# A change to a kernel

A Trainium2 kernel in raw Bass. Each change is traced through the code before it is run; then its result is given, and at the end why.

## The inputs

From the reference program:

~~~python
D_MODEL = 1024
BATCH = 1
SEQ = 512
DEPTH = 2
N_MIXERS = 2
HEAD_DIM = 64
A_Q_HEADS = 12
A_KV_HEADS = 4
A_GROUP = A_Q_HEADS // A_KV_HEADS
WINDOW = 128
BLOCK = 128
SPAN = BLOCK + 2 * WINDOW
B_HEADS = 12
GRID_W = 64
NB_ROWS_MAX = 8
NB_COLS = 16
MEM_HEADS = 4
MEM_LEN = 256
N_BUCKETS = 32
MAX_DISTANCE = 128
D_FF = -(-8 * D_MODEL // (3 * 256)) * 256
RMS_EPS = 1e-6
A_IN = (A_Q_HEADS + 2 * A_KV_HEADS + MEM_HEADS) * HEAD_DIM
B_IN = (3 * B_HEADS + MEM_HEADS) * HEAD_DIM
MIX_WIDTH = (A_Q_HEADS + MEM_HEADS) * HEAD_DIM
NEG = -1e30
DEPTH_2 = 1
CHUNK = 64
RWKV_HEAD_DIM = 64
RWKV_WIDTH = D_MODEL
RWKV_HEADS = RWKV_WIDTH // RWKV_HEAD_DIM
CONV_WIDTH = D_MODEL
CONV_KERNEL = 31
DECAY_LORA = D_MODEL // 16
A_LORA = D_MODEL // 16
V_LORA = D_MODEL // 32
G_LORA = D_MODEL // 8
D_FF_2 = -(-8 * D_MODEL // (3 * 256)) * 256
N_IN_COLS = 3 * RWKV_WIDTH + 2 * CONV_WIDTH + 2 * D_MODEL
LN_EPS = 1e-5
GN_EPS = 64e-5
_drawn_inputs = setup_inputs
def setup_inputs(seed=0):
    out = dict(first_inputs(seed))
    for name, value in second_inputs(seed + 1).items():
        if name != "x":
            out[name + "_2"] = value
    return out
def setup_inputs(seed=0):
    import zlib
    import numpy as np
    out = dict(_drawn_inputs(seed))
    spreads = {}
    factors = {'sink_a': 8.0,
     'post_ffn_norm_2': 3.04,
     'decay_w1_2': 3.373,
     'decay_w2_2': 3.676,
     'gn_w_2': 4.063,
     'gn_b_2': 48.262,
     'conv_b_2': 8.0,
     'conv_ln_b_2': 36.916,
     'conv_ln_w_2': 5.798}
    for name, (base, spread) in spreads.items():
        noise = np.random.default_rng([zlib.crc32(name.encode()), seed]).standard_normal(out[name].shape)
        drawn = base * np.exp(spread * noise) if base else spread * noise
        out[name] = __import__('jax').numpy.asarray(drawn.astype(out[name].dtype))
    for name, factor in factors.items():
        out[name] = (out[name] * factor).astype(out[name].dtype)
    return out
~~~

## The kernel

This version passes the check below. Parts that the changes do not touch are left out, as marked.

~~~python
import numpy as np
import concourse.bass as bass
from concourse import mybir
from contextlib import ExitStack
P = 128
D = 1024
KD = D // P
TOK = 512
NT = TOK // P
HD = 64
HEADS = 12
MEM = 256
# ... lines 13 to 15 left out
RH = D // HD
C = 64
NC = TOK // C
# ... lines 19 to 32 left out
        "k_k_2", "k_a_2", "r_k_2", "gn_w_2", "gn_b_2", "conv_b_2", "conv_ln_w_2", "conv_ln_b_2"]
V0 = {}
for _i, _n in enumerate(VECS):
# ... lines 36 to 41 stand in the diff
    half = np.arange(P) // HD
    c["head_ones"] = (half[:, None] == half[None, :]).astype(np.float32)
    rel = np.arange(-255, 257)
    n = -rel
    half, exact = 16, 8
# ... lines 47 to 67 left out
    levels = []
    for z in (1, 2, 4, 8, 16, 32):
# ... lines 70 to 86 stand in the diff
class Linear:
    def __init__(self, name, version, per_group):
        self.name, self.version, self.per_group = name, version, per_group
        self.panels = []
def build(nc, t, out, scratch):
# ... lines 92 to 95 left out
    with ctx:
# ... lines 97 to 100 left out
        sg = Signals()
        base = 16512
        cursor = [base]
        def at(name, shape, offset, dt=f32):
            return nc.alloc_sbuf_tensor_at(name, shape, dt, offset=offset)
        def take(name, shape, dt=f32):
            n = 4 * int(np.prod(shape[1:]))
            o = cursor[0]
            cursor[0] = o + (n + 31) // 32 * 32
# ... lines 110 to 116 stand in the diff
        ones_col = take("ones_col", [P, 8])
        eps = take("eps", [P, 8])
# ... lines 119 to 132 left out
        cursor[0] = o + 8192
        x_off = cursor[0]
# ... lines 135 to 140 stand in the diff
        for i in range(2):
            w_hi.append(at(f"w_hi{2 + i}", [P, KD, P], spare + 8192 * i, f32r))
            w_lo.append(at(f"w_lo{2 + i}", [P, KD, P], spare + 8192 * i + 4096, f32r))
        h_off = cursor[0]
# ... lines 145 to 148 left out
        big = cursor[0]
        unit = 16384
# ... lines 151 to 176 left out
        vec_rows = at("vec_rows", [P, 4, P], big + unit + 8192)
        memT = at("memT", [P, KD, MEM], big + 2 * unit)
        mem_sq = at("mem_sq", [P, KD, MEM], big + 2 * unit + 8192)
        mem_hi = [at("mem_hi0", [P, KD, MEM], big + 57344, f32r), at("mem_hi1", [P, KD, MEM], big + 49152, f32r)]
        mem_lo = [at("mem_lo0", [P, KD, MEM], big + 65536, f32r), at("mem_lo1", [P, KD, MEM], big + unit, f32r)]
        u_r, u_k, u_v, u_w, u_kk, u_b = (at(f"u_{n}", [P, KD, TOK], big + i * unit)
                                         for i, n in enumerate(("r", "k", "v", "w", "kk", "b")))
        x_hi = at("x_hi", [P, KD, TOK], big, f32r)
        x_lo = at("x_lo", [P, KD, TOK], big + unit, f32r)
        m_hi = at("m_hi", [P, KD, TOK], big, f32r)
# ... lines 187 to 198 stand in the diff
        y_rstd = at("y_rstd", [P, 64], big + 98304 + 512)
        pick = [at("pick0", [P, 8, HD], big + 98304 + 768, f32r), at("pick1", [P, 8, HD], o_mem + 4096, f32r)]
# ... lines 201 to 209 left out
        end = max(ro, ffo + 8192, so + 12288 + 3072 + 2048, big + 98304 + 768 + 2048)
        assert end <= nc.sbuf_usable_end, (end, nc.sbuf_usable_end)
        ps = ctx.enter_context(nc.psum_tensor("ps", [P, 8, 512], f32))
# ... lines 213 to 223 left out
        def cols(w, c0):
# ... lines 225 to 288 left out
        L = {}
# ... lines 290 to 305 left out
        used, hi_done, lo_done = sg["panel_used"], sg["w_hi_ready"], sg["w_lo_ready"]
# ... lines 307 to 359 left out
        def turned_parts(u, i):
            rows = [m for _, m, _ in u["v"]]
# ... lines 362 to 373 left out
        block = ctx.enter_context(nc.Block())
# ... lines 375 to 380 left out
        def oldest_first(slots_of):
            taken, slots = {}, []
            for p in range(len(panels)):
                for i in slots_of(p):
                    taken.setdefault(i, p - 0.5 if p >= 8 else i - 8)
                slot = min(slots_of(p), key=lambda i: taken[i])
# ... lines 387 to 397 left out
        for p, pan in enumerate(panels):
            count[raw_slot[p]] += 80 if pan.by_side else 32 if pan.split else 16
# ... lines 400 to 466 stand in the diff
        total, outs = 0, [0] * 8
        for m, product in enumerate(products):
# ... lines 469 to 474 left out
        bank_out = [sg[f"bank_out{i}"] for i in range(8)]
        def bank_clear(eng, bank):
            eng.wait_ge(bank_out[bank], outs[bank])
        def side(block):
            return slice(64 * block, 64 * block + 64)
        def written(eng, product, part=0):
            eng.wait_ge(sg["product_done"], done_at[product, part])
        def half_out(eng, kind, i, part=0):
            m = product_at[(kind, i)]
            if part in parts_of((kind, i)):
                eng.wait_ge(bank_out[2 * slot_of(m) + part], out_at[(kind, i), part])
# ... lines 486 to 491 stand in the diff
            name = VECS[i]
            cnt = VECS.count(name)
            if name == "r_k_2":
                rows = t[name][0].rearrange("(c e) n -> c (e n)", e=2)
            else:
                a = t[name] if len(t[name].shape) == 2 else t[name][0]
                rows = a.rearrange("v (c p) -> (v c) p", p=P)
# ... lines 499 to 557 left out
        def scale_by_decay(dve, c):
            d, inv = ps[:, decay_bank(c), :], ps[:, decay_bank(c) + 1, :]
            by_chunk = d.rearrange("p (n t) -> p n t", t=C)
            kk = u_kk[:, c, :].rearrange("p (n t) -> p n t", t=C)
# ... lines 562 to 568 left out
        def _(sp):
# ... lines 570 to 572 left out
            for p, pan in enumerate(panels):
                if p == 2:
                    sp.wait_ge(sg["rows_clear"], 1)
                    for dst, src in vec_loads[FIRST_LOADS:]:
                        sp.dma_start(dst, src).then_inc(sg["rest_loaded"], 16)
                    for dst, name in ((hot_s, "bucket_hot"), (table_s, "t5_table"), (oow_s, "out_of_window")):
                        sp.dma_start(dst[:, :], t[name]).then_inc(sg["bucket_loaded"], 16)
                if p == 4:
                    sp.dma_start(x_in[:, :, :], t["x"][0].rearrange("(n p) d -> p n d", p=P)).then_inc(sg["x_loaded"], 16)
                    for name, dst in (("head_ones", head_ones[:, :]), ("chunk_masks", masks[:, :, :])):
# ... lines 583 to 591 stand in the diff
                    product_out(sp, "x", NC - 1)
                    for c in range(KD):
                        sp.dma_start(u_kk[:, c, :], scratch["z"][c]).then_inc(sg[f"merge_in{c // 2}"], 16)
                    product_out(sp, "ys", NC - 1)
                    for c in range(KD):
                        sp.dma_start(u_w[:, c, :], scratch["z"][KD + c]).then_inc(sg[f"merge_in{c // 2}"], 16)
                    sp.dma_start(x_res[:, :, :], scratch["x"]).then_inc(sg["x_in_again"], 16)
                if raw_before[p] is not None:
                    sp.wait_ge(lo_done, raw_before[p] + 1)
# ... lines 601 to 659 left out
        def _(pool):
# ... lines 661 to 771 left out
            split_lo(L["rwkv_out"].p0 + 2)
            pool.wait_ge(sg["w_sig"], KD)
# ... lines 774 to 791 stand in the diff
                nc.gpsimd.tensor_scalar(u_v[:, c, :], u_v[:, c, :], vec("gn_b_2", c), None, ALU.add
                                        ).then_inc(sg["bonus_ready"], 1)
            pool.wait_ge(sg["bonus_ready"], KD)
            for c in range(1, KD):
                pool.wait_ge(sg["y_scaled"], c + 1)
                nc.gpsimd.tensor_tensor(u_r[:, c, :], u_r[:, c, :], u_v[:, c, :], ALU.add).then_inc(sg["y_bonus"], 1)
# ... lines 798 to 814 left out
        def _(act):
# ... lines 816 to 818 left out
            def link(ins):
                own[0] += 1
                ins.then_inc(sg["act_own"], 1)
                act.wait_ge(sg["act_own"], own[0])
# ... lines 823 to 1233 left out
            for m, (kind, i) in enumerate(products):
                slot = slot_of(m)
                for part in parts_of((kind, i)):
                    bank = 2 * slot + part
                    product = (kind, i)
# ... lines 1239 to 1246 left out
                    if kind == "sums":
                        written(act, product, part)
                        k = 16 * i + 8 * part
                        nc.scalar.activation(y_var[:, k:k + 8], ps[:, bank, 0:8], ACT.Copy).then_inc(bank_out[bank], 1)
# ... lines 1251 to 1256 left out
                        product_out(act, "bonus", 3)
                        rows_high(bank, 2 * part, 2 + part)
# ... lines 1259 to 1288 stand in the diff
            act.wait_ge(sg["y_rows"], 1)
            rows_high(Y_ROW_BANK, 3, 4)
            for c in range(KD):
                act.wait_ge(sg["t_ready"], n["t"] + c + 1)
                nc.scalar.activation(h_hi[:, c, :], u_r[:, c, :], ACT.Copy).then_inc(hh, 1)
# ... lines 1294 to 1304 left out
            for c, b in groups("rwkv_out"):
# ... lines 1306 to 1315 left out
        def _(dve):
            n = {"rms": 0, "spread": 0, "hid": 0, "step": 0, "post": 0, "gate": 0, "pre": 0, "scaled": 0}
            own = [0]
            def link(ins):
                own[0] += 1
                ins.then_inc(sg["dve_own"], 1)
                dve.wait_ge(sg["dve_own"], own[0])
# ... lines 1323 to 1727 left out
            def kk_inverse(p):
                norm, inv = head_stat[:, p % 2, 0, :], head_stat[:, p % 2, 1, :]
# ... lines 1730 to 1769 left out
            for row in (rows_hi, rows_lo):
                nc.vector.tensor_scalar(row[:, :], u_r[:, 0, :], 0.0, None, ALU.mult).then_inc(sg["head_rows_clear"], 1)
# ... lines 1772 to 1774 left out
            def heads(bank):
                return ps[:, bank, :].rearrange("p (h n) -> p h n", n=C)
# ... lines 1777 to 1814 stand in the diff
                        nc.vector.tensor_tensor(rows_lo[0:16, c0:c1], ps[0:16, bank, c0:c1],
                                                rows_hi[0:16, c0:c1].bitcast(f32), ALU.subtract).then_inc(bank_out[bank], 1)
                    elif kind == "bonus":
                        written(dve, product, part)
                        v = u_v[:, 2 * i + part, :]
                        nc.vector.tensor_tensor(v, v, ps[:, bank, :], ALU.mult).then_inc(bank_out[bank], 1)
# ... lines 1821 to 1900 left out
        def _(pe):
# ... lines 1902 to 2186 left out
                def turn(c):
                    freed(pe, l.g0 + c)
                    if V_FIRST[name] + c == 2:
                        pe.wait_ge(sg["x_new"], KD)
                    if V_FIRST[name] + c >= 2:
                        pe.wait_ge(sg["v_placed"], V_FIRST[name] + c - 1)
                    bank = 4 + 2 * (c % 2)
                    for w, (w0, m) in enumerate(V_WINDOWS[name]):
                        last = nc.tensor.transpose(ps[0:m, bank + w // 4, (w % 4) * P:(w % 4 + 1) * P],
                                                   v_chunk[c % 2][:, w0:w0 + m], ident[:, :])
                    last.then_inc(sg["v_turned"], 1)
# ... lines 2198 to 2313 left out
            def beside(i):
# ... lines 2315 to 2343 left out
            def tokens(j, cb):
                return slice((2 * j + cb) * C, (2 * j + cb + 1) * C)
            def spread_of_heads(c, bank):
                two = pick[c // 4][:, 2 * (c % 4):2 * (c % 4) + 2, :].rearrange("p e n -> p (e n)")
                nc.tensor.matmul(ps[:, bank, :], two, rows_hi[:, :], start=True, stop=False)
                return nc.tensor.matmul(ps[:, bank, :], two, rows_lo[:, :], start=False, stop=True)
            for m, (kind, i) in enumerate(products):
                slot = slot_of(m)
                banks = (2 * slot, 2 * slot + 1)
# ... lines 2353 to 2379 stand in the diff
                        half_out(pe, "ys", i - 1, 1)
                    for column in range(4):
# ... lines 2382 to 2388 stand in the diff
                elif kind == "u":
# ... lines 2390 to 2451 stand in the diff
                                             u_r[side(e), c, i * C:(i + 1) * C], start=(c == 0), stop=False)
                    product_out(pe, "u", i)
# ... lines 2454 to 2456 left out
                        last = nc.tensor.matmul(ps[side(e), banks[0], c * C:(c + 1) * C], wk["uv"][:, j % 2, cb, h, :],
                                                wk["mrbk"][:, j % 2, cb, h, :], start=False, stop=(c == KD - 1))
                    last.then_inc(sg["product_done"], 1)
# ... lines 2460 to 2463 left out
                            last = nc.tensor.matmul(ps[side(e), banks[1], c * C:(c + 1) * C], wk["bk"][:, cb, h, :],
                                                    wk["uv"][:, j % 2, cb, h, :], start=True, stop=True)
# ... lines 2466 to 2565 left out
    for name, shape in (("tvec", (HEADS, 16, 512)), ("rpb_rows", (16, 8 * (HEADS * 8 * 31 + 16) + 16)), ("x", (P, KD, TOK)), ("z", (2 * KD, P, TOK)),
                        ("conv", (KD, P, TOK))):
# ... lines 2568 to 2572 left out
~~~

## The check

Each version is built for the chip and then run in the instruction-level simulator with its race detector on. The run must end, and the outputs must be finite and agree with the reference within bounds. A version can fail by a data race, a semaphore race, a deadlock, NaN or inf, wrong values, a read of memory that it has not written, or a refusal by the build. The simulator fills memory that was never written with NaN and refuses most reads of bytes that still belong to an earlier tile.

## Change 1, to the kernel above

~~~diff
--- before.py
+++ after.py
@@ -36,6 +36,8 @@
     V0.setdefault(_n, _i)
 V_DW = 32
 N_VEC = 64
+M_STRICT, M_INCL, M_LOW, M_EYE, M_CENTER, M_BLOCKS, N_MASKS = 0, 1, 2, 4, 5, 7, 8
+BS, NB = 16, 4
 def constants():
     c = {}
     c["ident"] = np.eye(P, dtype=np.float32)
@@ -70,17 +72,20 @@
         bs, bt = i[:, None] // z, i[None, :] // z
         levels.append((bt == bs + 1) & (bs % 2 == 0))
     eye = np.eye(C, dtype=bool)
-    lists = [i[:, None] < i[None, :], i[:, None] <= i[None, :], levels[0] | eye]
-    lists += [(level | eye).T for level in levels] + [eye]
-    lists.append(np.eye(C) - 1.0 / HD)
-    mm = np.stack([np.concatenate([a, a], 0) for a in lists], 1).astype(np.float32)
+    lists = [i[:, None] < i[None, :], i[:, None] <= i[None, :]]
+    lists += [(level | eye).T for level in levels[4:]] + [eye]
+    mm = np.zeros((P, N_MASKS, C), np.float32)
+    mm[:, :M_CENTER] = np.stack([np.concatenate([a, a], 0) for a in lists], 1)
+    p = np.arange(P)
+    mm[:, M_CENTER:M_BLOCKS] = (np.eye(P) - (p[:, None] // HD == p[None, :] // HD) / HD).reshape(P, 2, C)
+    mm[:, M_BLOCKS, 0:NB] = p[:, None] % C // BS == np.arange(NB)[None, :]
+    mm[:, M_BLOCKS, BS:2 * BS] = p[:, None] % BS == np.arange(BS)[None, :]
     c["chunk_masks"] = mm
     r = np.ones((P, TOK), np.float32)
     r[:, ::C] = 0.0
     c["chunk_starts"] = r
     return c
 CONST_SHAPES = {k: v.shape for k, v in constants().items()}
-M_STRICT, M_INCL, M_UP, M_LOW, M_EYE, M_CENTER = 0, 1, 2, 3, 9, 10
 class Panel:
     def __init__(self, src, kc, scale=None, split=False, by_side=False):
         self.src, self.kc, self.scale, self.split, self.by_side = src, kc, scale, split, by_side
@@ -110,7 +115,7 @@
             return at(name, shape, o, dt)
         ident = take("ident", [P, P])
         head_ones = take("head_ones", [P, P])
-        masks = take("masks", [P, 11, C])
+        masks = take("masks", [P, N_MASKS, C])
         vecs = take("vecs", [P, N_VEC * KD])
         omu = take("omu", [P, 4, KD])
         sinks = take("sinks", [P, HEADS])
@@ -135,6 +140,7 @@
         x_res = take("x_res", [P, KD, TOK])
         spare = cursor[0]
         cursor[0] += 12288
+        raw_off = cursor[0]
         raw = take("raw", [P, 4, KD, P])
         w_hi = [take(f"w_hi{i}", [P, KD, P], f32r) for i in range(2)]
         w_lo = [take(f"w_lo{i}", [P, KD, P], f32r) for i in range(2)]
@@ -187,12 +193,16 @@
         m_lo = at("m_lo", [P, KD, TOK], big + 2 * unit, f32r)
         ro = big + 6 * unit
         wk = {}
-        for n, shape, o in (("lab_eye", [P, RH, C], h_off), ("triT", [P, 2, RH, C], h_off + 4096),
-                            ("tri", [P, RH, C], h_off + 12288), ("z", [P, RH, C], h_off + 16384),
-                            ("lak", [P, RH, C], h_off + 20480), ("xx", [P, 2, 2, 8, C], h_off + 24576),
-                            ("mrbk", [P, 2, 2, RH, C], x_off), ("bk", [P, 2, RH, C], x_off + 16384),
+        for n, shape, o in (("mrbk", [P, 2, 2, RH, C], h_off), ("lak", [P, RH, C], h_off + 16384),
+                            ("tri", [P, RH, C], h_off + 20480), ("z", [P, 2, 8, C], h_off + 24576),
+                            ("xx", [P, 2, 8, C], h_off + 28672), ("lab", [P, 4, RH, C], raw_off),
+                            ("bk", [P, 2, RH, C], x_off), ("triT", [P, 2, 8, C], x_off + 8192),
+                            ("triT_last", [P, 2, 8, C], x_off + 12288), ("inv", [P, 4, RH, BS], x_off + 16384),
+                            ("rows", [P, BS, 2, BS], x_off + 20480), ("cols", [P, BS, 2, RH], x_off + 22528),
                             ("uv", [P, 2, 2, RH, C], big + 3 * unit)):
             wk[n] = at("wk_" + n, shape, o)
+        step_of = at("step_of", [P, 2 * C], x_off + 22528)
+        u_all = at("u_all", [P, 6, KD, TOK], big)
         state = at("state", [P, KD, HD], x_off + 24576)
         rk_stat = at("rk_stat", [P, 64], big + 98304)
         y_var = at("y_var", [P, 64], big + 98304 + 256)
@@ -400,67 +410,44 @@
             loaded_at.append(count[raw_slot[p]])
         def freed(eng, g):
             eng.wait_ge(bank_free[g % 4], g // 4 + 1)
-        LEVELS = 5
-        SIDE_OF_Z = (None, None, "second", "both", "second", "both")
-        SIDE_OF_TURN = (None, "second", "first", "first", "first", "first")
-        def bit_of(colour, h):
-            first, second = h >> 1 & 1, h >> 2 & 1
-            return {None: 0, "first": first, "second": second, "both": first ^ second}[colour]
-        def place(colour, h):
-            first, second, e = h >> 1 & 1, h >> 2 & 1, h & 1
-            column = {None: h % 8, "second": 2 * first + e}.get(colour, 2 * second + e)
-            return bit_of(colour, h), slice(column * C, column * C + C)
-        def four_ways(colour, half):
-            heads = range(8 * half, 8 * half + 8)
-            if colour is None:
-                return [(h, cb) for h in heads for cb in range(2)]
-            stay, cross = ([h for h in heads if bit_of(colour, h) == b] for b in range(2))
-            return [(h, cb) for pair in zip(stay, cross) for h in pair for cb in range(2)]
-        def placed(colour, tile, slot):
-            two = ps[:, 2 * slot:2 * slot + 2, 0:4 * C]
-            if colour is None:
-                return [(tile, ps[:, 2 * slot, :].rearrange("p (h n) -> p h n", n=C))]
-            if colour == "second":
-                return [(tile.rearrange("p (b k) n -> p b k n", b=2), two.rearrange("p b (k n) -> p b k n", n=C))]
-            if colour == "first":
-                return [(tile.rearrange("p (q b k) n -> p b q (k n)", b=2, k=2), two.rearrange("p b (q m) -> p b q m", q=2))]
-            pairs = tile.rearrange("p (g k) n -> p g k n", k=2)
-            return [(pairs[:, (slice(0, 4, 3), slice(1, 3))[b]], two[:, b, :].rearrange("p (g k n) -> p g k n", g=2, k=2))
-                    for b in range(2)]
+        LEVELS = (4, 5)
+        def place(h):
+            return 8 * (h >> 3) + 2 * (h & 3) + (h >> 2 & 1)
+        def lab_column(c):
+            return 4 * (c >> 1 & 1) + 2 * (c >> 2) + (c & 1)
         def xx_slot(h):
             return 4 * (h & 1) + 2 * (h >> 3) + (h >> 1 & 1)
         def halves_of(kind, *key):
             return [(kind, key + (half,)) for half in range(2)]
-        def turns(j, l):
-            if l == LEVELS:
-                return halves_of("triT", j, l)
-            return [(kind, (j, l, half)) for half in range(2) for kind in ("tri", "triT")]
+        def inverse(j, l):
+            (za, zb), (ta, tb) = halves_of("z", j, l), halves_of("turn", j, l - 1)
+            return [za, ta, zb, tb]
         products = []
         for j in range(NC // 2):
-            products += [("labT", j), ("lakT", j)]
+            first, last = inverse(j, LEVELS[0]), inverse(j, LEVELS[1])
+            middle, end = halves_of("tri", j), halves_of("triT", j)
+            pairs0, pairs1 = halves_of("pairs", j, 0), halves_of("pairs", j, 1)
             if j == 0:
-                products += [("v", j), ("mr", (j, 0)), ("mr", (j, 1))] + halves_of("tri_first", j)
-                beside = {1: [("bk", (0, 0))], 2: [("bk", (0, 1))], 3: [], 4: []}
-                after = {}
+                products += [("lab", 0), ("lab", 1), ("v", 0), ("bk", (0, 0)), ("bk", (0, 1)), ("lab", 2), ("lab", 3)]
+                products += first + pairs0 + middle + pairs1 + last + [("lv", 0)] + end
             else:
                 x0, u0, ys0, x1, u1, ys1 = [(k, i) for i in (2 * j - 2, 2 * j - 1) for k in ("x", "u", "ys")]
-                products += [x0, ("v", j), ("mr", (j, 0)), ("mr", (j, 1)), u0] + halves_of("tri_first", j)
-                bk0, bk1 = ([("bk", (j - 1, cb))] if j > 1 else [] for cb in range(2))
-                products += bk0
-                beside = {1: [ys0], 2: [x1], 3: [u1], 4: [ys1]}
-                after = {1: [("rows", 0)] if j == NC // 2 - 1 else [], 2: bk1, 3: [("sums", j - 2)] if j >= 2 else []}
-            beside[LEVELS] = [("lv", j)]
-            for l in range(1, LEVELS + 1):
-                products += halves_of("z", j, l) + beside[l] + turns(j, l) + after.get(l, [])
+                products += [x0] + first + [u0] + pairs0 + middle + [ys0, ("bk", (j, 0))] + last + [x1] + pairs1 + [u1]
+                products += end + [("v", j)]
+                products += [("rows", 0)] if j == NC // 2 - 1 else []
+                products += [ys1]
+                products += [("sums", j - 2)] if j >= 2 else []
+                products += [("bk", (j, 1))] if j < NC // 2 - 1 else []
+                products += [("lv", j)]
         x0, u0, ys0, x1, u1, ys1 = [(k, i) for i in (NC - 2, NC - 1) for k in ("x", "u", "ys")]
-        products += [x0, ("bk", (NC // 2 - 1, 0)), u0, ("bonus", 0), ("sums", 2), ys0,
+        products += [x0, ("bonus", 0), u0, ("sums", 2), ys0,
                      ("bonus", 1), x1, ("bonus", 2), ("bonus", 3), u1, ("rstd", 0), ys1]
         product_at = {p: m for m, p in enumerate(products)}
         assert len(product_at) == len(products)
         def slot_of(m):
             return (m - len(products)) % 4
         def parts_of(product):
-            if product[0] in ("tri_first", "z", "tri", "triT", "x") or product == ("ys", NC - 1):
+            if product[0] in ("pairs", "z", "turn", "tri", "triT", "x") or product == ("ys", NC - 1):
                 return (0,)
             return (0, 1)
         done_at, out_at, before_at = {}, {}, []
@@ -486,6 +473,24 @@
         def product_out(eng, kind, i):
             half_out(eng, kind, i, 0)
             half_out(eng, kind, i, 1)
+        def block_inverse(eng, link):
+            rows = wk["rows"]
+            for k in range(1, BS - 1):
+                n = BS - 1 - k
+                shape = [P, n, 2, k]
+                step = step_of[:, 0:2 * n * k].rearrange("p (i q j) -> p i q j", q=2, j=k)
+                below = rows[:, k + 1:, :, 0:k]
+                link(eng.tensor_tensor(step, rows[:, k + 1:, :, k:k + 1].broadcast_to(shape),
+                                       rows[:, k:k + 1, :, 0:k].broadcast_to(shape), ALU.mult))
+                ins = eng.tensor_tensor(below, below, step, ALU.add)
+                if k < BS - 2:
+                    link(ins)
+            return ins
+        def spread_blocks(eng, j):
+            shape = [P, RH, NB, BS]
+            return eng.tensor_tensor(wk["tri"][:, :, :].rearrange("p h (q n) -> p h q n", n=BS),
+                                     wk["inv"][:, j, :, :].unsqueeze(2).broadcast_to(shape),
+                                     masks[:, M_BLOCKS, 0:NB].unsqueeze(1).unsqueeze(3).broadcast_to(shape), ALU.mult)
         vec_loads = []
         i = 0
         while i < len(VECS):
@@ -583,9 +588,12 @@
                         sp.dma_start(dst, t[name]).then_inc(sg["late_loaded"], 16)
                     sp.dma_start(sinks[:, :], bass.AP(t["sink_a"].tensor, t["sink_a"].offset, [[0, P], [1, HEADS]])
                                  ).then_inc(sg["sink_loaded"], 16)
+                if p == L["rwkv_out"].p0 + 2:
+                    written(sp, ("z", (NC // 2 - 1, LEVELS[1], 1)))
                 if p == L["rwkv_out"].p0 + 6:
                     for par in range(2):
                         sp.wait_ge(sg[f"z_out{par}"], 16 * 3 * KD // 2)
+                    product_out(sp, "pairs", (NC // 2 - 1, 1, 1))
                     product_out(sp, "bk", (NC // 2 - 1, 0))
                     for c in range(KD):
                         sp.dma_start(u_b[:, c, :], scratch["conv"][c]).then_inc(sg[f"merge_in{c // 2}"], 16)
@@ -774,18 +782,24 @@
             pool.wait_ge(sg["b_tilde"], KD)
             pool.wait_ge(sg["k_tilde"], KD)
             pool.dma_start(g2[:, :], t["g_2_2"][0]).then_inc(sg["g2_loaded"], 16)
+            pool_own = [0]
+            def link(ins):
+                pool_own[0] += 1
+                ins.then_inc(sg["pool_own"], 1)
+                pool.wait_ge(sg["pool_own"], pool_own[0])
             for j in range(NC // 2):
+                product_out(pool, "lab", j)
+                pool.wait_ge(sg["blocks_read"], j // 2 + 1)
                 for e in range(2):
-                    half_out(pool, "labT", j, e)
-                    w = wk["lab_eye"][:, e::2, :]
+                    w = wk["lab"][:, j, 8 * e:8 * e + 8, :]
                     nc.gpsimd.tensor_tensor(w, w, masks[:, M_EYE:M_EYE + 1, :].broadcast_to([P, 8, C]), ALU.add
                                             ).then_inc(sg["lab_eye"], 1)
-                pool.wait_ge(sg["lab_eye"], 2 * j + 2)
-                for half in range(2):
-                    hs = slice(8 * half, 8 * half + 8)
-                    nc.gpsimd.tensor_tensor(wk["triT"][:, j % 2, hs, :], wk["lab_eye"][:, hs, :],
-                                            masks[:, M_UP:M_UP + 1, :].broadcast_to([P, 8, C]), ALU.mult
-                                            ).then_inc(sg["triT_first"], 1)
+            pool.wait_ge(sg["blocks_turned"], 2)
+            block_inverse(nc.gpsimd, link).then_inc(sg["blocks_inverted"], 1)
+            for j in range(1, NC // 2):
+                pool.wait_ge(sg["blocks_back"], j // 2 + 1)
+                written(pool, ("turn", (j - 1, LEVELS[0], 1)))
+                spread_blocks(nc.gpsimd, j).then_inc(sg["tri_first"], 1)
             for c in range(KD):
                 if c % 2 == 0:
                     product_out(pool, "bonus", c // 2)
@@ -1259,30 +1273,28 @@
                     if kind == "v":
                         written(act, product, part)
                         for cb in range(2):
-                            ins = nc.scalar.activation(wk["uv"][side(1 - cb), i % 2, cb, part::2, :], src[side(1 - cb)], ACT.Copy)
+                            ins = nc.scalar.activation(wk["uv"][side(1 - cb), i % 2, cb, 8 * part:8 * part + 8, :],
+                                                       src[side(1 - cb)], ACT.Copy)
                         ins.then_inc(bank_out[bank], 1)
                     if kind == "bk":
                         written(act, product, part)
-                        nc.scalar.activation(wk["bk"][:, i[1], part::2, :], src, ACT.Copy).then_inc(bank_out[bank], 1)
+                        nc.scalar.activation(wk["bk"][:, i[1], 8 * part:8 * part + 8, :], src, ACT.Copy
+                                             ).then_inc(bank_out[bank], 1)
                     if kind == "lv":
                         written(act, product, part)
-                        nc.scalar.activation(wk["xx"][:, i % 2, part, :, :], src, ACT.Copy).then_inc(bank_out[bank], 1)
+                        nc.scalar.activation(wk["xx"][:, part, :, :], src, ACT.Copy).then_inc(bank_out[bank], 1)
                     if kind == "u":
                         written(act, product, part)
                         dst = wk["uv"][side(i % 2), i // 2 % 2, i % 2, :, :].rearrange("p (f q k) n -> p q f (k n)", f=2, q=2)
                         nc.scalar.activation(dst[:, part], ps[side(i % 2), bank, :].rearrange("p (f m) -> p f m", f=2), ACT.Copy
                                              ).then_inc(bank_out[bank], 1)
-                    if kind == "triT":
-                        j, l, half = i
+                    if kind in ("turn", "triT") or kind == "tri" and i[1] == 1:
+                        half = i[-1]
                         written(act, product)
-                        for dst, src in placed(SIDE_OF_TURN[l], wk["triT"][:, j % 2, 8 * half:8 * half + 8, :], slot):
-                            ins = nc.scalar.activation(dst, src, ACT.Copy)
-                        ins.then_inc(bank_out[bank], 1)
-                    if kind == "tri" and i[2] == 1:
-                        written(act, product)
-                        for dst, src in placed(SIDE_OF_Z[i[1]], wk["tri"][:, 8:16, :], slot):
-                            ins = nc.scalar.activation(dst, src, ACT.Copy)
-                        ins.then_inc(bank_out[bank], 1)
+                        dst = (wk["tri"][:, 8:16, :].rearrange("p (k b) n -> p b k n", b=2) if kind == "tri" else
+                               wk[{"turn": "triT", "triT": "triT_last"}[kind]][:, :, 4 * half:4 * half + 4, :])
+                        nc.scalar.activation(dst, ps[:, bank:bank + 2, 0:4 * C].rearrange("p b (k n) -> p b k n", n=C), ACT.Copy
+                                             ).then_inc(bank_out[bank], 1)
             act.wait_ge(sg["y_sums"], 1)
             nc.scalar.activation(y_var[:, 48:64], ps[:, Y_SUM_BANK, 0:16], ACT.Sqrt, scale=1.0 / HD, bias=eps[:, 2:3]
                                  ).then_inc(sg["y_std"], 1)
@@ -1777,38 +1789,79 @@
             def mask(i, shape):
                 m = masks[:, i:i + 1, :]
                 return (m if len(shape) == 3 else m.unsqueeze(1)).broadcast_to(shape)
+            def mask4(i, parts):
+                m = masks[parts, i:i + 1, :].unsqueeze(1)
+                return m.broadcast_to([m.shape[0], 2, 4, C])
+            def blocks_of(batch):
+                lab = wk["lab"][:, 2 * batch:2 * batch + 2, :, :].rearrange("p j h n -> p (j h) n")
+                by_row = wk["cols"][:, :, :, :].rearrange("p t j h -> p (j h) t")
+                added = masks[:, M_BLOCKS, BS:2 * BS].unsqueeze(1).broadcast_to([P, 2 * RH, BS])
+                for j in (2 * batch, 2 * batch + 1):
+                    product_out(dve, "lab", j)
+                for q in range(NB):
+                    ins = nc.vector.scalar_tensor_tensor(by_row, lab[:, :, q * BS:q * BS + BS], masks[:, M_BLOCKS, q:q + 1],
+                                                         added, ALU.mult, ALU.add)
+                    if q == NB - 1:
+                        ins.then_inc(sg["blocks_read"], 1)
+                        dve.wait_ge(sg["blocks_read"], batch + 1)
+                    else:
+                        link(ins)
+                    added = by_row
+                nc.vector.transpose(wk["rows"][:, :, :, :], wk["cols"][:, :, :, :]).then_inc(sg["blocks_turned"], 1)
+                dve.wait_ge(sg["blocks_turned"], batch + 1)
+            def blocks_back(batch):
+                nc.vector.transpose(wk["inv"][:, 2 * batch:2 * batch + 2, :, :].rearrange("p j h n -> p n j h"),
+                                    wk["rows"][:, :, :, :].rearrange("p i q j -> p j q i")).then_inc(sg["blocks_back"], 1)
             dve.wait_ge(sg["state_clear"], 1)
+            dve.wait_ge(lo_done, L["rwkv_out"].p0 + 2)
             for m, (kind, i) in enumerate(products):
                 slot = slot_of(m)
                 for part in parts_of((kind, i)):
                     bank = 2 * slot + part
                     product = (kind, i)
-                    if kind in ("labT", "lakT", "mr"):
+                    two = ps[:, 2 * slot:2 * slot + 2, 0:4 * C]
+                    if kind == "lab":
                         written(dve, product, part)
-                        mk, dst = {"labT": (M_STRICT, wk["lab_eye"][:, part::2, :]), "lakT": (M_STRICT, wk["lak"][:, part::2, :])
-                                   }.get(kind, (M_INCL, None))
-                        if kind == "mr":
-                            dst = wk["mrbk"][:, i[0] % 2, i[1], part::2, :]
-                        nc.vector.tensor_tensor(dst, heads(bank), mask(mk, [P, 8, C]), ALU.mult).then_inc(bank_out[bank], 1)
-                    elif kind in ("tri_first", "z"):
-                        half = i[-1]
-                        hs = slice(8 * half, 8 * half + 8)
-                        colour, mk, tile = ((None, M_LOW, wk["tri"]) if kind == "tri_first" else
-                                            (SIDE_OF_Z[i[1]], M_LOW + i[1], wk["z"]))
+                        dst = wk["lab"][:, i, :, :].rearrange("p (g e b) n -> p e b g n", e=2, b=2)[:, part]
+                        nc.vector.tensor_tensor(dst, ps[:, bank, :].rearrange("p (b g n) -> p b g n", b=2, n=C),
+                                                mask(M_STRICT, [P, 2, 4, C]), ALU.mult).then_inc(bank_out[bank], 1)
+                        if i % 2 and part:
+                            batch = i // 2
+                            if batch == 0:
+                                blocks_of(batch)
+                                link(block_inverse(nc.vector, link))
+                                blocks_back(batch)
+                                dve.wait_ge(sg["blocks_back"], 1)
+                                spread_blocks(nc.vector, 0).then_inc(sg["tri_first"], 1)
+                    elif kind == "pairs":
+                        j, cb, half = i
                         written(dve, product)
-                        for dst, src in placed(colour, tile[:, hs, :], slot):
-                            ins = nc.vector.tensor_tensor(dst, src, mask(mk, list(dst.shape)), ALU.mult)
-                        ins.then_inc(bank_out[bank], 1)
-                    elif kind == "tri" and i[2] == 0:
+                        by_head = ps[:, bank:bank + 2, :].rearrange("p e (c n) -> p e c n", n=2 * C)
+                        dst = wk["mrbk"][:, j % 2, cb, 8 * half:8 * half + 8, :].rearrange("p (c e) n -> p e c n", e=2)
+                        nc.vector.tensor_tensor(dst, by_head[:, :, :, 0:C], mask4(M_INCL, slice(0, P)), ALU.mult)
+                        dst = wk["lak"][side(1 - cb), 8 * half:8 * half + 8, :].rearrange("p (c e) n -> p e c n", e=2)
+                        nc.vector.tensor_tensor(dst, by_head[side(1 - cb), :, :, C:2 * C], mask4(M_STRICT, side(1 - cb)), ALU.mult
+                                                ).then_inc(bank_out[bank], 1)
+                        if i == (0, 1, 1):
+                            blocks_of(1)
+                    elif kind == "z":
+                        j, l, half = i
                         written(dve, product)
-                        for dst, src in placed(SIDE_OF_Z[i[1]], wk["tri"][:, 0:8, :], slot):
-                            ins = nc.vector.tensor_copy(dst, src)
-                        ins.then_inc(bank_out[bank], 1)
+                        nc.vector.tensor_tensor(wk["z"][:, :, 4 * half:4 * half + 4, :],
+                                                two.rearrange("p b (k n) -> p b k n", n=C),
+                                                mask(M_LOW + l - LEVELS[0], [P, 2, 4, C]), ALU.mult).then_inc(bank_out[bank], 1)
+                        if i == (1, LEVELS[1], 1):
+                            dve.wait_ge(sg["blocks_inverted"], 1)
+                            blocks_back(1)
+                    elif kind == "tri" and i[1] == 0:
+                        written(dve, product)
+                        nc.vector.tensor_copy(wk["tri"][:, 0:8, :].rearrange("p (k b) n -> p b k n", b=2),
+                                              two.rearrange("p b (k n) -> p b k n", n=C)).then_inc(bank_out[bank], 1)
                     elif kind == "x":
                         written(dve, product)
                         product_out(dve, "lv", i // 2)
-                        x = wk["xx"][:, i // 2 % 2, i % 2, :, :].rearrange("p (e k) n -> p e (k n)", e=2)
-                        nc.vector.tensor_tensor(x, ps[:, 2 * slot:2 * slot + 2, 0:4 * C], x, ALU.add).then_inc(bank_out[bank], 1)
+                        x = wk["xx"][:, i % 2, :, :].rearrange("p (e k) n -> p e (k n)", e=2)
+                        nc.vector.tensor_tensor(x, two, x, ALU.add).then_inc(bank_out[bank], 1)
                     elif kind in ("rows", "rstd"):
                         dve.wait_ge(sg["rows_hi"], part + (1 if kind == "rows" else 3))
                         c0, c1 = 2 * part * P, (3 * P if (kind, part) == ("rstd", 1) else 2 * (part + 1) * P)
@@ -2353,27 +2406,41 @@
                 for bank, count in zip(banks, before_at[m]):
                     if count:
                         pe.wait_ge(bank_out[bank], count)
-                if kind in ("v", "bk", "labT", "lakT", "mr"):
+                if kind == "lab":
                     for c in range(KD):
+                        column = slice(lab_column(c) * C, lab_column(c) * C + C)
                         for e in range(2):
-                            rows = side(e)
-                            dst = ps[:, banks[e], c * C:(c + 1) * C]
-                            if kind == "v":
-                                work = [(1 - cb, u_v[rows, c, tokens(i, cb)], masks[rows, M_CENTER, :]) for cb in range(2)]
-                            elif kind == "bk":
-                                work = [(block, src[rows, c, tokens(*i)], masks[rows, M_EYE, :])
-                                        for src, block in ((u_b, i[1]), (u_k, 1 - i[1]))]
-                            elif kind == "labT":
-                                work = [(cb, u_b[rows, c, tokens(i, cb)], u_kk[rows, c, tokens(i, cb)]) for cb in range(2)]
-                            elif kind == "lakT":
-                                work = [(1 - cb, u_k[rows, c, tokens(i, cb)], u_kk[rows, c, tokens(i, cb)]) for cb in range(2)]
-                            else:
-                                work = [(block, src[rows, c, tokens(*i)], u_r[rows, c, tokens(*i)])
-                                        for src, block in ((u_b, i[1]), (u_k, 1 - i[1]))]
-                            for block, lhs, rhs in work:
-                                last = nc.tensor.matmul(dst[side(block)], lhs, rhs, start=True, stop=True)
+                            for cb in range(2):
+                                last = nc.tensor.matmul(ps[side(cb), banks[e], column], u_b[side(e), c, tokens(i, cb)],
+                                                        u_kk[side(e), c, tokens(i, cb)], start=True, stop=True)
                             if c == KD - 1:
                                 last.then_inc(sg["product_done"], 1)
+                elif kind == "pairs":
+                    j, cb, half = i
+                    for c in range(4 * half, 4 * half + 4):
+                        for e in range(2):
+                            dst, at_c = ps[:, banks[e], c % 4 * 2 * C:(c % 4 + 1) * 2 * C], tokens(j, cb)
+                            nc.tensor.matmul(dst[side(cb), 0:C], u_b[side(e), c, at_c], u_r[side(e), c, at_c], start=True, stop=True)
+                            last = nc.tensor.matmul(dst[side(1 - cb)].rearrange("p (w n) -> p w n", w=2), u_k[side(e), c, at_c],
+                                                    u_all[side(e), 0:5:4, c, at_c], start=True, stop=True)
+                    last.then_inc(sg["product_done"], 1)
+                elif kind == "v":
+                    for c in range(KD):
+                        dst = ps[:, banks[c // 4], c % 4 * P:(c % 4 + 1) * P]
+                        for cb in range(2):
+                            last = nc.tensor.matmul(dst[side(1 - cb)], u_v[:, c, tokens(i, cb)],
+                                                    masks[:, M_CENTER:M_BLOCKS, :].rearrange("p a n -> p (a n)"),
+                                                    start=True, stop=True)
+                        if c % 4 == 3:
+                            last.then_inc(sg["product_done"], 1)
+                elif kind == "bk":
+                    for c in range(KD):
+                        dst = ps[:, banks[c // 4], c % 4 * P:(c % 4 + 1) * P]
+                        for src, block in ((u_b, i[1]), (u_k, 1 - i[1])):
+                            turn = nc.tensor.matmul if block else nc.tensor.transpose
+                            last = turn(dst[side(block)], src[:, c, tokens(*i)], ident[:, :])
+                        if c % 4 == 3:
+                            last.then_inc(sg["product_done"], 1)
                 elif kind == "x":
                     pe.wait_ge(sg["state_clear"], 1)
                     if i:
@@ -2382,7 +2449,7 @@
                         for e in range(2):
                             for second in range(2):
                                 h = 8 * (column // 2) + 4 * second + 2 * (column % 2) + e
-                                last = nc.tensor.matmul(ps[side(i % 2 ^ second), banks[e], column * C:(column + 1) * C],
+                                last = nc.tensor.matmul(ps[side(second), banks[e], column * C:(column + 1) * C],
                                                         u_kk[side(e), h // 2, i * C:(i + 1) * C], state[side(e), h // 2, :],
                                                         start=True, stop=True)
                     last.then_inc(sg["product_done"], 1)
@@ -2390,62 +2457,81 @@
                     j, cb = i // 2, i % 2
                     product_out(pe, "x", i)
                     for half in range(2):
-                        half_out(pe, "triT", (j, LEVELS, half))
+                        half_out(pe, "triT", (j, half))
                     for column in range(8):
                         for second in range(2):
                             h = 8 * (column // 4) + 4 * second + column % 4
-                            r = side(cb ^ second)
+                            r = side(second)
                             last = nc.tensor.matmul(ps[side(cb), banks[second], column * C:(column + 1) * C],
-                                                    wk["triT"][r, j % 2, h, :], wk["xx"][r, j % 2, cb, xx_slot(h), :],
+                                                    wk["triT_last"][r, cb, column, :], wk["xx"][r, cb, xx_slot(h), :],
                                                     start=True, stop=True)
                             if column == 7:
                                 last.then_inc(sg["product_done"], 1)
                 elif kind == "lv":
-                    product_out(pe, "lakT", i)
+                    for cb in range(2):
+                        for half in range(2):
+                            half_out(pe, "pairs", (i, cb, half))
                     product_out(pe, "v", i)
                     for column in range(8):
                         for cb in range(2):
                             for second in range(2):
                                 h = 8 * (column // 2 % 2) + 4 * second + 2 * (column % 2) + column // 4
                                 r = side(1 - cb)
-                                last = nc.tensor.matmul(ps[side(cb ^ second), banks[cb], column * C:(column + 1) * C],
+                                last = nc.tensor.matmul(ps[side(second), banks[cb], column * C:(column + 1) * C],
                                                         wk["lak"][r, h, :], wk["uv"][r, i % 2, cb, h, :], start=True, stop=True)
                             if column == 7:
                                 last.then_inc(sg["product_done"], 1)
-                elif kind == "tri_first":
+                elif kind == "z":
+                    j, l, half = i
+                    if l == LEVELS[0]:
+                        pe.wait_ge(sg["lab_eye"], 2 * j + 2)
+                        pe.wait_ge(sg["tri_first"], j + 1)
+                    else:
+                        half_out(pe, "tri", (j, half))
+                    for k in range(4):
+                        for cb in range(2):
+                            for second in range(2):
+                                h = 8 * half + 4 * second + k
+                                last = nc.tensor.matmul(ps[side(second), banks[cb], k * C:(k + 1) * C], wk["lab"][side(cb), j, place(h), :],
+                                                        wk["tri"][side(cb), place(h), :], start=True, stop=True)
+                    last.then_inc(sg["product_done"], 1)
+                elif kind == "turn":
+                    j, l, half = i
+                    if l == LEVELS[0]:
+                        half_out(pe, "tri", (j, half))
+                    else:
+                        pe.wait_ge(sg["tri_first"], j + 1)
+                    for k in range(4):
+                        for cb in range(2):
+                            both = wk["tri"][side(cb), 8 * half + 2 * k:8 * half + 2 * k + 2, :].rearrange("p b n -> p (b n)")
+                            last = nc.tensor.transpose(ps[:, banks[cb], k * C:(k + 1) * C], both, ident[side(cb), side(cb)])
+                    last.then_inc(sg["product_done"], 1)
+                elif kind == "tri":
                     j, half = i
-                    pe.wait_ge(sg["lab_eye"], 2 * j + 2)
-                    for h, cb in four_ways(None, half):
-                        b, column = place(None, h)
-                        last = nc.tensor.matmul(ps[side(cb), banks[b], column], wk["lab_eye"][side(cb), h, :],
-                                                masks[side(cb), M_EYE, :], start=True, stop=True)
+                    half_out(pe, "z", (j, LEVELS[0], half))
+                    half_out(pe, "turn", (j, LEVELS[0] - 1, half))
+                    for k in range(4):
+                        for cb in range(2):
+                            for second in range(2):
+                                at_h = (side(second), cb, 4 * half + k)
+                                last = nc.tensor.matmul(ps[side(cb), banks[second], k * C:(k + 1) * C], wk["triT"][at_h],
+                                                        wk["z"][at_h], start=True, stop=True)
                     last.then_inc(sg["product_done"], 1)
-                elif kind in ("z", "tri", "triT"):
-                    j, l, half = i
-                    colour = SIDE_OF_TURN[l] if kind == "triT" else SIDE_OF_Z[l]
-                    if kind == "z":
-                        half_out(pe, *(("tri_first", (j, half)) if l == 1 else ("tri", (j, l - 1, half))))
-                    else:
-                        half_out(pe, "z", i)
-                        if l == 1:
-                            pe.wait_ge(sg["triT_first"], 2 * j + half + 1)
-                        else:
-                            half_out(pe, "triT", (j, l - 1, half))
-                    for h, cb in four_ways(colour, half):
-                        b, column = place(colour, h)
-                        at_z = side(cb ^ bit_of(SIDE_OF_Z[l], h))
-                        z, triT = wk["z"][at_z, h, :], wk["triT"][at_z, j % 2, h, :]
-                        if kind == "z":
-                            dst, lhs, rhs = at_z, wk["lab_eye"][side(cb), h, :], wk["tri"][side(cb), h, :]
-                        elif kind == "tri":
-                            dst, lhs, rhs = side(cb), triT, z
-                        else:
-                            dst, lhs, rhs = side(cb ^ bit_of(SIDE_OF_Z[l], h) ^ b), z, triT
-                        last = nc.tensor.matmul(ps[dst, banks[b], column], lhs, rhs, start=True, stop=True)
+                elif kind == "triT":
+                    j, half = i
+                    half_out(pe, "z", (j, LEVELS[1], half))
+                    half_out(pe, "turn", (j, LEVELS[0], half))
+                    for k in range(4):
+                        for cb in range(2):
+                            for second in range(2):
+                                at_h = (side(second), cb, 4 * half + k)
+                                last = nc.tensor.matmul(ps[side(second), banks[cb], k * C:(k + 1) * C], wk["z"][at_h],
+                                                        wk["triT"][at_h], start=True, stop=True)
                     last.then_inc(sg["product_done"], 1)
                 elif kind == "ys":
                     j, cb = i // 2, i % 2
-                    product_out(pe, "mr", (j, cb))
+                    for half in range(2):
+                        half_out(pe, "pairs", (j, cb, half))
                     for c in range(KD):
                         for e in range(2):
                             nc.tensor.matmul(ps[side(e), banks[0], c * C:(c + 1) * C], state[side(e), c, :],
~~~

### Trace

1. Hunks in order.
 - Masks: list cut to strict, incl, two LOW levels, eye; CENTER becomes two slots, BLOCKS one; `masks` is `[P, 8, C]`.
 - SBUF: `raw_off`; `lab` over `raw`; `mrbk, lak, tri, z, xx` in `h_off`; `bk, triT, triT_last, inv, rows, cols` in `x_off`; `step_of` over `cols`; `u_all` over the six u tensors.
 - Products: new `lab`, `pairs`, `turn`; only levels 4 and 5.
 - Helpers `block_inverse`, `spread_blocks`.
 - SP: a wait at `p0 + 2`, another at `p0 + 6`.
 - Pool: eye add, inverse of batch 1, spreads for j = 1..3.
 - ACT and DVE: new evacuations, DVE block transposes.
 - PE: new matmul and transpose loops.

2. Masks. `lists` holds 2 + 2 + 1 = 5 entries, and `mm[:, :M_CENTER]` takes 5. `levels[4:]` is z = 16 and 32. M_LOW = 2 with `M_LOW + l - LEVELS[0]` gives 2 and 3; M_EYE = 4. CENTER spans 5..6, BLOCKS is 7, N_MASKS 8. Every index agrees.

3. Bytes. mrbk 16384, lak to 20480, tri to 24576, z to 28672, xx to 32768, which is where the old xx ended. In x_off: bk to 8192, triT to 12288, triT_last to 16384, inv (4·16·16·4 = 4096) to 20480, rows to 22528, cols to 24576, then state. lab is 16384, exactly raw. step_of is 512 B inside cols; its largest use is k = 7, n = 8: 112 of 128 elements. No overlap beyond the declared ones.

4. Does the block inverse compute the right thing? `cols[p, t, jh]` = lab's diagonal block column t plus one where p % 16 = t. The Trainium skill's VectorE page says the engine transposes independent 32×32 blocks. Each group of 32 is (j, h) for one t, so `rows[jh, t, q, s]` is L[s, t] with unit diagonal, lower in (t, s). At step k, rows k+1.. gain L[i,k]·X[k, 0:k]; row k is already final and column k still original, since step k touches only columns below k. First k = 1, n = 14; last k = 14, n = 1. This is the inverse of I − L. `blocks_back` reads (j, q, i) and writes (n, j, h), so inv[p, j, h, n] = X[p % 16, n]. `spread_blocks` puts it in column block p % 64 // 16. Correct.

5. Ordering of that chain. Each multiply is linked before the add, each add before the next multiply. The last add carries `link` on DVE or `blocks_inverted` on Pool. step_of overwrites cols only after `blocks_turned`: DVE waits for it inside `blocks_of`, Pool waits for 2. `blocks_of(1)` follows the `blocks_back >= 1` wait, so rows is free. Pool adds the eye to lab only after `blocks_read >= j // 2 + 1`. Closed.

6. Head placement. Take c = 5, e = 1, h = 11: lab_column = 4·0 + 2·1 + 1 = 3, so b = 0, g = 3; the destination 4g + 2e + b is 14; place(11) = 8 + 6 + 0 = 14. z uses h = 8·half + 4·second + k, giving place 8·half + 2k + second. turn transposes positions 2k and 2k+1 to sides 0 and 1 in bank cb, so triT[side(second), cb, 4·half + k] matches z's layout. tri writes banks[second], and the copy `(k b)` restores 2k + second. u's column 4·half + k matches triT_last. For lv, column 5 with second 0 gives h = 0 + 0 + 2 + 1 = 3, and xx_slot(3) = 4 + 0 + 1 = 5. Consistent.

7. pairs. `u_all[.., 0:5:4, ..]` takes r and kk. u_b·u_r goes to side(cb) columns 0:C; u_k·(r, kk) to side(1-cb), both halves. DVE reads 0:C on all partitions and C:2C on side(1-cb) only, so the unwritten quarter is never read. v's rhs is block-diagonal over 128 rows; bank c // 4 yields heads 8·part.., matching the ACT slices.

8. Row tiles in one PSUM bank. lab, pairs and x use bank e for rows side(e); z, turn and lv tie the bank to the row tile; u and tri use banks[second] with rows side(second). triT is the exception: rows side(second) write both banks. Its output partitions are also side(second), so the two row tiles meet in a bank only in different quadrants, which the PSUM page measured as clean, while AWS's wording there is stricter. A residual doubt, no demonstrated collision.

9. Counts. lab, v, bk, lv and u increment `product_done` twice, for parts (0, 1); pairs, z, turn, tri and triT once, for (0,). Agrees with `parts_of`.

10. Reuse. tri: Pool's spread(j) waits for turn(j-1, 4, 1), which follows the last z read on PE, and matmuls complete in order. xx: lv(j) comes after u(2j-1). triT_last: `end` comes after u1. bk(j,0) after ys0, bk(j,1) after ys1. lak(j) is rewritten after lv(j-1). lab: SP waits for z(3, 5, 1), the last reader, before raw is reloaded; DVE waits for `lo_done` p0 + 2 before writing lab. u_b's reload waits for pairs(3,1,1) and bk(3,0); bk(3,1) no longer exists, and it would have fed only a state after the last chunk.

11. Deadlock? z(0,4) needs tri_first 1 (DVE, after lab 1) and lab_eye 2 (Pool, after blocks_read 1). blocks_read 2 comes at pairs(0,1,1), which needs neither of Pool's later steps. Pool inverts, then spreads j = 1 after turn(0,4,1). j = 2 needs blocks_back 2, done by DVE at z(1,5,1) after blocks_inverted. j = 3 repeats with turn(2,4,1). No cycle. tri_first's increment 1 from DVE precedes Pool's through turn(0,4,1), so its order is fixed.

12. New early write: bk(0,0) is now product 3, and ACT writes it at x_off without passing DVE's `state_clear` wait. Its PE inputs come after the u tensors are final, but the last readers of x_off and any ACT wait are left out. Likewise w_lo3 at spare + 12288 covers lab's first 4096 bytes, and which panels use that slot is not printed. Neither shows a fault in printed lines.

13. Operands: DVE and Pool use at most three free dims; Pool touches SBUF only; the DVE writes are fp32.

14. Weighing: the algebra, layout, counts and waits close. The riskiest access is lab over raw, closed by `written(sp, ("z", (NC // 2 - 1, LEVELS[1], 1)))` together with DVE's `lo_done` wait. What remains is a possible race on x_off or w_lo3 in unseen lines. The forecast is a pass.

Verdict before the run: it passes the check (chance of passing: 66 in 100).

### Result

The version read memory that it had not written, or went out of bounds.

~~~text
RuntimeError: Attempt to read data for sbuf tensor u_all_138 (id: 95) accessed memory that's potentially conflicting with
  - u_r_114 (line 110, 
~~~

## Trying a fix

The message says a read of `u_all` touches bytes that conflict with `u_r`; it is cut after "line 110". The 138 and 114 are name suffixes; 95 is the id of `u_all`, and line 110 is given for `u_r`. The change adds `u_all` at `big`, over `u_r` and five more u tensors. Nothing printed writes through `u_all`, so the bytes still belong to `u_r` when `pairs` reads `u_all[side(e), 0:5:4, c, at_c]`. The address is right (indices 0 and 4 are r and kk), but the owner is not. A repair has to read each operand through its own tensor. Making the six tensors views of `u_all` would reach into left-out writers; two matmuls stay local. `step_of` over `cols` is written before each read and needs no repair.

~~~diff
--- before.py
+++ after.py
@@ -203,5 +203,4 @@
             wk[n] = at("wk_" + n, shape, o)
         step_of = at("step_of", [P, 2 * C], x_off + 22528)
-        u_all = at("u_all", [P, 6, KD, TOK], big)
         state = at("state", [P, KD, HD], x_off + 24576)
         rk_stat = at("rk_stat", [P, 64], big + 98304)
@@ -2422,6 +2421,7 @@
                             dst, at_c = ps[:, banks[e], c % 4 * 2 * C:(c % 4 + 1) * 2 * C], tokens(j, cb)
                             nc.tensor.matmul(dst[side(cb), 0:C], u_b[side(e), c, at_c], u_r[side(e), c, at_c], start=True, stop=True)
-                            last = nc.tensor.matmul(dst[side(1 - cb)].rearrange("p (w n) -> p w n", w=2), u_k[side(e), c, at_c],
-                                                    u_all[side(e), 0:5:4, c, at_c], start=True, stop=True)
+                            for w, src in enumerate((u_r, u_kk)):
+                                last = nc.tensor.matmul(dst[side(1 - cb), w * C:(w + 1) * C], u_k[side(e), c, at_c],
+                                                        src[side(e), c, at_c], start=True, stop=True)
                     last.then_inc(sg["product_done"], 1)
                 elif kind == "v":
~~~

The two matmuls write the same columns, r into 0:C and kk into C:2C, and read the owning tensors. `last` is still the final matmul in queue order, so `product_done` keeps its counts, and no space total grows. Both outputs are closed single matmuls on disjoint columns. What may remain is a second fault behind the first read of `pairs`: the Pool inverse, batch 1, or a race over `raw` or `x_off` in left-out lines. A pass is more likely than not. Chance of passing: 72 in 100.

The patched version passed the check.

The run confirms that no other fault showed once the `u_all` read was gone; the patched version was not run on a chip. The patch only quiets the check: the same operands reach the same columns, with no wait added. It gives up the joint matmul over r and kk for the `u_k` side, leaving two per head; the shared `pairs` slots and evacuations stay. The line that makes the six u tensors is printed, so turning them into views of `u_all` is another place to mend; whether their left-out uses would accept views is not shown.

## Why change 1 failed

The deciding rule is the check's: it refuses most reads of bytes that still belong to an earlier tile, this matmul operand's among them. Before the change, the `mr` and `lakT` products read r and kk through `u_r` and `u_kk`, their own tensors. On a chip the addresses were right: the step of 16384 elements is below the 32768 that the Trainium skill's SBUF page reports as failing, and stays inside the 24576-element row. The failing version on a chip: not run.

The trace in hindsight. Step 7 went wrong. It says "`u_all[.., 0:5:4, ..]` takes r and kk", which is true of the addresses, and never asks who writes those bytes under the name `u_all`. Step 1 had even recorded "`u_all` over the six u tensors". Searching the diff for `u_all` gives one declaration, one read and no write, which together with the check's rule was enough before the run.

Step 3 closes with "No overlap beyond the declared ones", treating a declared alias as harmless. The same sentence also passes over `w_lo3`, which step 12 itself finds on `lab`'s first 4096 bytes.

Step 14 repeats the omission: it names `lab` over `raw` as the riskiest access, leaves `u_all` out of what remains open, and forecasts a pass.

Step 8 also calls triT "the exception"; the `ys` product likewise has `state[side(e), c, :]` feeding `ps[side(e), banks[0], ...]`, again with matching quadrants. The step is also wrong that the PSUM page measured this as clean: the clean runs there pair two different engines. For two row tiles of TensorE the page reports collisions in one bank and quadrant, and quotes AWS that different row tiles cannot access one bank at the same time.

Step 10 says that `bk(3,1)` "no longer exists". The old list had none either: its last `bk` was `("bk", (NC // 2 - 1, 0))`, and its `bk1` reached only j - 1 = 2.

The patch leaves in place the code behind the doubt of step 8 and those of step 12, which rest on left-out lines. The patched version passed the check with them, but it was not run on a chip.

To carry over. When a change adds a tensor name over existing SBUF bytes, find a write under that same name before its first read, with no write to those bytes under another name in between; correct offsets alone do not satisfy this checker. Reading each operand through the tensor that wrote it keeps writes and reads under one owner.
